# A change to a kernel

A Trainium2 kernel in Tile. Each change is traced through the code before it is run; then its result is given, and at the end why.

## The inputs

From the reference program:

~~~python
D_MODEL = 1024
BATCH = 1
SEQ = 256
DEPTH = 1
CHUNK = 64
LEFT_CHUNKS = 8
BAND = LEFT_CHUNKS + 1
N_HEADS = 16
HEAD_DIM = 64
D_ATTN = N_HEADS * HEAD_DIM
MAX_REL = 128
D_RNN = D_MODEL
N_RG_BLOCKS = 16
RG_BLOCK = D_RNN // N_RG_BLOCKS
CONV_W = 4
RG_C = 8.0
D_FF = ((8 * D_MODEL // 3 + 255) // 256) * 256
IN_COLS = 3 * D_ATTN + 2 * D_RNN + 2 * D_MODEL
EPS = 1e-6
NEG_INF = -1e30
DEPTH_2 = 2
N_A = DEPTH_2 // 2
N_B = DEPTH_2 - N_A
D_FF_2 = ((8 * D_MODEL // 3 + 127) // 128) * 128
FFN_RES_SCALE = 0.5
D_A = 2 * D_MODEL
CHUNK_2 = 128
SGU_GROUPS = 8
SGU_GROUP_DIM = D_A // SGU_GROUPS
SB_HEADS = 16
SB_HEAD_DIM = D_MODEL // SB_HEADS
SB_KV_HEADS = 4
SB_GROUP = SB_HEADS // SB_KV_HEADS
Q_BLOCK = 128
NORM_EPS = 1e-6
LN_EPS = 1e-5
_drawn_inputs = setup_inputs
def setup_inputs(seed=0):
    out = dict(first_inputs(seed))
    for name, value in second_inputs(seed + 1).items():
        if name != "x":
            out[name + "_2"] = value
    return out
def setup_inputs(seed=0):
    import zlib
    import numpy as np
    out = dict(_drawn_inputs(seed))
    spreads = {}
    factors = {'b_merge': 25.842,
     'conv_b': 3.2,
     'b_rg_r': 45.292,
     'b_rg_i': 30.01,
     'ffn_norm_2': 3.855,
     'mix_norm_2': 3.931,
     'a_ln_g_2': 32.289,
     'a_ln_b_2': 32.185,
     'a_b_s_2': 4.838,
     'kv_norm_2': 19.639,
     'final_norm_2': 8.295}
    for name, (base, spread) in spreads.items():
        noise = np.random.default_rng([zlib.crc32(name.encode()), seed]).standard_normal(out[name].shape)
        drawn = base * np.exp(spread * noise) if base else spread * noise
        out[name] = __import__('jax').numpy.asarray(drawn.astype(out[name].dtype))
    for name, factor in factors.items():
        out[name] = (out[name] * factor).astype(out[name].dtype)
    return out
~~~

## The kernel

This version passes the check below. Parts that the changes do not touch are left out, as marked.

~~~python
import numpy as np
import concourse.bacc as bacc
import concourse.bass as bass
import concourse.tile as tile
from concourse import mybir
from concourse.bass_utils import run_bass_kernel_spmd
from concourse.masks import make_identity
F32 = mybir.dt.float32
F32R = mybir.dt.float32r
BF16 = mybir.dt.bfloat16
AF = mybir.ActivationFunctionType
ALU = mybir.AluOpType
AX = mybir.AxisListType.X
PSUM = bass.MemoryType.PSUM
S = 256
D = 1024
FF = 2816
NJ = FF // 128
NEG = -1e30
NB = 8
LA = NB - 1
NRAW = 3
def ffn_plan(n):
    w, o = f"{n}_in", f"{n}_out"
    g = [[("K", w, kp, (0, NJ, 1, NJ + 1)) for kp in pair] for pair in ((0, 1), (2, 3))]
    for kind, i in ffn_order():
        if kind == "G":
            g.append([("A", w, i), ("A", w, NJ + i)])
        else:
            g.append([("R", o, 2 * i), ("R", o, 2 * i + 1)])
    return g
def ffn_order():
    seq, j, r = [("G", 2), ("G", 3), ("G", 4), ("R", 0)], 5, 1
    while j < NJ:
        for _ in range(2):
            if j < NJ:
                seq.append(("G", j))
                j += 1
        seq.append(("R", r))
        r += 1
    return seq + [("R", i) for i in range(r, NJ // 2)]
def kplan(w, cts):
    return [[("K", w, kp, cts) for kp in pair] for pair in ((0, 1), (2, 3))]
def aplan(w, cts):
    return [[("A", w, cts[i]), ("A", w, cts[i + 1])] for i in range(0, len(cts), 2)]
def rplan(w, n):
    return [[("R", w, i), ("R", w, i + 1)] for i in range(0, n, 2)]
# ... lines 48 to 53 left out
    g += kplan("w_in", (16, 17, 18, 19)) + kplan("w_in", (20, 21, 22, 23))
    g += aplan("w_in", (0, 8)) + rplan("rnn_out", 8)
    for j in range(1, 8):
        g += aplan("w_in", (j, 8 + j))
    g += rplan("attn_out", 8)
    g += kplan("w_o", (0, 1, 2, 3)) + kplan("w_o", (4, 5, 6, 7))
    g += ffn_plan("f0")
    g += ffn_plan("f1")
    for c in range(4):
        g += kplan("a_in", tuple(16 + 4 * c + i for i in range(4)))
    g += aplan("a_in", range(16)) + rplan("a_out", 16)
    g += ffn_plan("f2")
    g += ffn_plan("f3")
    g += kplan("kv", (0, 1, 2, 3))
    g += aplan("q2", range(8))
    o = [("K", "o2", kp, tuple(range(4 * half, 4 * half + 4))) for half, kp in O2_ORDER]
    g += [[o[i], o[i + 1]] for i in range(0, 8, 2)]
    g += ffn_plan("f4")
    return g
PLAN = make_plan()
PARAMS = [
    ("norm_mix_g", 8), ("conv_w", 32), ("conv_b", 8), ("b_r", 8), ("b_i", 8), ("lam", 8),
    ("b_merge", 16), ("norm_ffn_g", 8), ("final_norm_g", 8), ("ffn_norm", 32), ("mix_norm", 16),
    ("ln_g", 16), ("ln_b", 16), ("kv_norm", 8), ("final_norm", 8),
]
OFF = {}
NPAR = 0
for _n, _c in PARAMS:
    OFF[_n] = NPAR
    NPAR += _c
class Builder:
    def __init__(self, tc, dram, pools):
        self.tc, self.nc, self.dram = tc, tc.nc, dram
        self.cp, self.rawp, self.hlp, self.accp, self.wkp = pools
        self.ci = 0
        self.preps = 0
        self.loads = 0
        self.raw = {}
        self.hl = {}
        self.gens = []
        self.R = None
        self.rcol = None
    @property
    def gi(self):
        return self.ci // 2
    def take(self):
        h, l = self.hl.pop(self.ci)
        spec = PLAN[self.ci // 2][self.ci % 2]
        self.ci += 1
        return h, l, spec
    def sb(self, name, shape, dt=F32):
        return self.cp.tile(shape, dt, tag=name, name=name)
    def wk(self):
        return self.wkp.tile([128, 2, 256], F32, tag="wk", name="wk")
    def acc(self):
        return self.accp.tile([128, 2, 256], F32, tag="acc", name="acc")
    def load(self):
        g = self.loads
        if g >= len(PLAN):
            return
        self.loads += 1
        self.raw[g] = self.rawp.tile([128, 2048], F32, tag="raw", name="raw")
        self.nc.sync.dma_start(self.raw[g], self.dram["w"][g])
        if g == 4:
            self.nc.sync.dma_start(self.gw, self.dram["gates"])
    def prep(self, pieces=1):
        n = self.preps
        g, c = divmod(n, 2)
        if g >= len(PLAN):
            return
        self.preps += 1
        nc = self.nc
        raw = self.raw[g][:, c * 1024:(c + 1) * 1024]
        h = self.hlp.tile([128, 1024], F32R, tag="h", name="h")
        l = self.hlp.tile([128, 1024], F32R, tag="l", name="l")
        w = 1024 // pieces
        for i in range(pieces):
            s = slice(i * w, (i + 1) * w)
            nc.scalar.activation(h[:, s], raw[:, s], AF.Copy)
            nc.vector.tensor_tensor(l[:, s], raw[:, s], h[:, s].bitcast(F32), op=ALU.subtract)
        self.hl[n] = (h, l)
        if c == 1:
            del self.raw[g]
            if self.loads < g + 1 + NRAW:
                self.load()
    def spawn(self, gen):
        self.gens.append(gen)
    def start(self, gen):
        next(gen)
        self.gens.append(gen)
    def refill(self, most=2):
        ahead = LA if self.ci > 12 else 4
        for _ in range(most):
            if self.preps < self.ci + ahead:
                self.prep()
    def rounds(self, n=2):
        for _ in range(n):
            keep = []
            for g in self.gens:
                try:
                    next(g)
                    keep.append(g)
                except StopIteration:
                    pass
            self.gens = keep
    def drain(self):
        while self.gens:
            self.rounds(1)
    def group(self, kinds, emit, mid=None, end=None, fills=(2, 2)):
        g = self.gi
        assert tuple(c[0:2] for c in PLAN[g]) == kinds, (g, PLAN[g], kinds)
        for c, hook in ((0, mid), (1, end)):
            emit(c, *self.take())
            if hook:
                hook()
            self.rounds()
            self.refill(fills[c])
    def mm(self, out, lhsT, rhs, start, stop):
        self.nc.tensor.matmul(out, lhsT, rhs, start=start, stop=stop, skip_group_check=True)
    def mm3(self, out, wh, wl, xh, xl, start, stop):
        self.mm(out, wh, xh, start, False)
        self.mm(out, wh, xl, False, False)
        self.mm(out, wl, xh, False, stop)
    def pe_k(self, h, l, kp, xs, outs):
        XH, XL = xs
        order = [(kk, o) for kk in range(2) for o in range(4)]
        if kp == 3:
            order = [(kk, o) for o in range(4) for kk in range(2)]
        for kk, o in order:
            k = 2 * kp + kk
            s = slice(kk * 512 + o * 128, kk * 512 + o * 128 + 128)
            self.mm3(outs[o], h[:, s], l[:, s], XH[:, k, :], XL[:, k, :],
                     start=(k == 0 and o % 2 == 0), stop=(k == 7))
    def pe_a(self, h, l, xs, out, first):
        XH, XL = xs
        for k in range(8):
            s = slice(k * 128, k * 128 + 128)
            self.mm3(out, h[:, s], l[:, s], XH[:, k, :], XL[:, k, :], start=(first and k == 0), stop=(k == 7))
    def pe_r(self, h, l, zh, zl, accs, first, last):
        for o in range(8):
            s = slice(o * 128, o * 128 + 128)
            self.mm3(accs[o // 2][:, o % 2, :], h[:, s], l[:, s], zh, zl,
                     start=(first and o % 2 == 0), stop=last)
    def pe_nat(self, h, l, kp, xs, banks):
        XH, XL = xs
        for kk in range(2):
            k = 2 * kp + kk
            s = slice(kk * 512, kk * 512 + 512)
            for t in range(2):
                ts = slice(t * 128, t * 128 + 128)
                out = banks[t].rearrange("p a b -> p (a b)")
                self.mm(out, XH[:, k, ts], h[:, s], k == 0, False)
                self.mm(out, XH[:, k, ts], l[:, s], False, False)
                self.mm(out, XL[:, k, ts], h[:, s], False, k == 7)
    def par(self, name, i, n=1):
        return self.P[:, OFF[name] + i:OFF[name] + i + n]
    def split_h(self, p, src, g, xs):
        for f in range(2):
            k = 2 * p + f
            self.nc.scalar.activation(xs[0][:, k, :], src[p][:, f, :], AF.Copy, scale=self.par(*g(k)))
    def split_l(self, p, src, g, xs):
        for f in range(2):
            k = 2 * p + f
            self.nc.vector.scalar_tensor_tensor(
                xs[1][:, k, :], src[p][:, f, :], self.par(*g(k)), xs[0][:, k, :].bitcast(F32),
                op0=ALU.mult, op1=ALU.subtract)
    def squares(self, src, dst):
        nc = self.nc
        for p in range(4):
            nc.scalar.activation(dst[p], src[p], AF.Square)
        for p in range(1, 4):
            nc.vector.tensor_tensor(dst[0], dst[0], dst[p], op=ALU.add)
        nc.vector.tensor_tensor(dst[0][:, 0, :], dst[0][:, 0, :], dst[0][:, 1, :], op=ALU.add)
    def stat_mm(self, acc, st, col, first):
        for t in range(2):
            self.mm(st[:, 0, col + t:col + t + 1], acc[:, 0, t * 128:(t + 1) * 128], self.ones[:, 0:1], first and t == 0, True)
    def rpow(self, dst, src):
        self.nc.gpsimd.tensor_tensor(dst, src, self.mhalf[:, 0:src.shape[1]], op=ALU.pow)
    def bcast_mm(self, bank, half, col, start):
        for t in range(2):
            self.mm(bank[:, half, t * 128:(t + 1) * 128], col[:, t:t + 1].to_broadcast([128, 128]), self.ident,
                    start and t == 0, True)
    def stats_a(self, pool=None, kv=False):
        nc = self.nc
        self.st = (pool or self.acc)()
        self.R, self.rcol = (self.Rkv, self.rckv) if kv else (self.Rt, self.rc)
        self.stat_mm(self.sq[0], self.st, 0, True)
        nc.vector.tensor_scalar(self.v2, self.st[:, 0, 0:2], 1.0 / D, 1e-6, op0=ALU.mult, op1=ALU.add)
        self.rpow(self.rcol, self.v2)
    def stats_b(self):
        self.bcast_mm(self.st, 1, self.rcol, False)
        self.nc.scalar.activation(self.R, self.st[:, 1, :], AF.Copy)
    def Rpair(self):
        return self.R.unsqueeze(1).to_broadcast([128, 2, 256])
    def mulR(self, dst, bank):
        self.nc.vector.tensor_tensor(dst, bank, self.Rpair(), op=ALU.mult)
    def hl_split(self, src, zh, zl):
        self.nc.scalar.activation(zh, src, AF.Copy)
        self.nc.vector.tensor_tensor(zl, src, zh.bitcast(F32), op=ALU.subtract)
    def resid(self, p, bank, scale):
        if scale == 1.0:
            self.nc.vector.tensor_tensor(self.X[p], bank, self.X[p], op=ALU.add)
        else:
            self.nc.vector.scalar_tensor_tensor(self.X[p], bank, scale, self.X[p], op0=ALU.mult, op1=ALU.add)
    def setup(self):
        nc, dram = self.nc, self.dram
        self.P = self.sb("par", [128, 224])[:, 0:NPAR]
        self.X = [self.sb(f"x{p}", [128, 2, 256]) for p in range(4)]
        self.XS = (self.sb("xh", [128, 8, 256], F32R), self.sb("xl", [128, 8, 256], F32R))
        self.RR = [self.sb(f"rr{i}", [128, 8, 256], F32R) for i in range(4)]
        self.SA = self.sb("sa", [128, 2080])[:, 0:8 * 259]
        self.SL = {c: self.sb("s" + c, [128, 2048]) for c in "bcdfgh"}
        self.ident = self.sb("ident", [128, 128])
        self.ones = self.sb("ones", [128, 128])
        self.mhalf = self.sb("mhalf", [128, 2])
        self.Rt = self.sb("rt", [128, 256])
        self.R1 = self.sb("r1t", [128, 256])
        self.Rkv = self.sb("rkv", [128, 256])
        self.rckv = self.sb("rckv", [128, 16])[:, 0:2]
        self.v2 = self.sb("v2", [128, 2])
        self.rc = self.sb("rc", [128, 2])
        self.tiny = self.sb("tiny", [128, 1])
        self.c8 = self.sb("c8", [128, 8])
        self.nc8 = self.sb("nc8", [128, 8])
        self.half = self.sb("half", [128, 24])
        self.sq = self.view("b", 4)
        nc.scalar.dma_start(self.P, dram["par"])
        x_load = lambda p: nc.sync.dma_start(self.X[p], dram["x"][:, 2 * p:2 * p + 2, :])
        for f in range(2):
            nc.sync.dma_start(self.X[0][:, f, :], dram["x"][:, f, :])
        self.warm_up()
        for g in range(2):
            t = self.rawp.tile([128, 2048], F32, tag="raw", name="raw")
            for c in range(2):
# ... lines 288 to 300 left out
    def warm_up(self):
        nc = self.nc
        nc.vector.memset(self.SL["c"][:, 0:64], 0.0)
        junk = self.SL["c"][:, 0:64].bitcast(BF16)
        bank = self.wk()
        for _ in range(40):
            self.mm(bank[:, 0, 0:128], junk, junk, True, True)
        nc.scalar.preload_act_table_set("exp_and_others")
    def view(self, c, n):
        t = self.SL[c]
        w = 2048 // n
        return [t[:, i * w:(i + 1) * w].rearrange("p (a b) -> p a b", b=256) for i in range(n)]
    def start_k(self, kinds, outs, fills=((2, 2), (2, 2))):
        for gi in range(2):
            self.group(kinds, lambda c, h, l, s: self.pe_k(h, l, s[2], self.XS, outs), fills=fills[gi])
    def block1(self):
        nc, dram = self.nc, self.dram
        SA, SL, RR = self.SA, self.SL, self.RR
# ... lines 319 to 333 left out
        w = ("A", "w_in")
        b = [self.wk(), self.wk()]
        self.start_k((("K", "w_in"),) * 2, [b[0][:, 0, :], b[0][:, 1, :], b[1][:, 0, :], b[1][:, 1, :]])
        def xr_ev(bank, p):
            self.mulR(xr[:, 2 * p:2 * p + 2, 3:259], bank)
            yield
        def a_group(dst_ev, first=None, hold=False):
            bank = self.wk()
            self.group((w, w), lambda c, h, l, s: self.pe_a(h, l, self.XS, bank[:, c, :], c == 0), mid=first,
                       end=None if hold else lambda: self.spawn(dst_ev(bank)))
            return bank
        b.append(a_group(None, self.stats_a, hold=True))
        def first():
            self.stats_b()
            for p in range(3):
                self.spawn(xr_ev(b[p], p))
        a_group(lambda bk: xr_ev(bk, 3), first)
        self.spawn(self.lru(xr, xc, rt, it, gr, gb, ga, gw))
        def mul_ev(dst, p):
            def f(bank):
                self.mulR(dst[:, 2 * p:2 * p + 2, :], bank)
                yield
            return f
# ... lines 357 to 362 left out
        V = SL["c"].rearrange("p (t c) -> p t c", c=1024)
        for cg in range(2):
            banks = [self.wk(), self.wk()]
            def v_ev(banks=banks, cg=cg):
                for t in range(2):
                    nc.scalar.activation(V[:, t, cg * 512:(cg + 1) * 512], banks[t].rearrange("p a b -> p (a b)"),
                                         AF.Copy, scale=self.rcol[:, t:t + 1])
                    yield
# ... lines 371 to 375 left out
        PT = self.carve("b", 1024, 2, 384) + self.carve("d", 1536, 1, 384) + self.carve("f", 1536, 1, 384)
# ... lines 377 to 379 left out
        OH, OL = RR[2], RR[3]
        def att(j, bank, s_alloc, t_alloc):
# ... lines 382 to 391 left out
            for h in range(2):
                ps = s_alloc().rearrange("p a b -> p (a b)")
                sps.append(ps)
                r = slice(64 * h, 64 * h + 64)
                self.mm(ps[:, 0:128], q[r, 0, 0:128], q[r, 1, 0:128], True, True)
                self.mm(ps[:, 128:384], q[r, 0, 128:256], q[r, 1, :], False, True)
            ss = [sS[(2 * j + h) % 4] for h in range(2)]
            sm = [small[:, (2 * j + h) % 4, :] for h in range(2)]
            def bias_add(h):
                nc.vector.scalar_tensor_tensor(ss[h], sps[h][:, 0:384], 0.125, bt[:, h, :], op0=ALU.mult, op1=ALU.add)
            def maxes(h):
                nc.vector.tensor_reduce(sm[h][:, 0:1], ss[h][:, 0:128], AX, ALU.max, negate=True)
                nc.vector.tensor_reduce(sm[h][:, 1:2], ss[h][:, 128:384], AX, ALU.max, negate=True)
            def exps(h):
                nc.scalar.activation(ss[h][:, 0:128], ss[h][:, 0:128], AF.Exp, bias=sm[h][:, 0:1],
                                     accum_out=sm[h][:, 2:3])
                nc.scalar.activation(ss[h][:, 128:384], ss[h][:, 128:384], AF.Exp, bias=sm[h][:, 1:2],
                                     accum_out=sm[h][:, 3:4])
            def norm(h):
                nc.vector.reciprocal(sm[h][:, 4:6], sm[h][:, 2:4])
                nc.vector.tensor_scalar(ss[h][:, 0:128], ss[h][:, 0:128], sm[h][:, 4:5], None, op0=ALU.mult)
                nc.scalar.activation(ss[h][:, 128:384], ss[h][:, 128:384], AF.Copy, scale=sm[h][:, 5:6])
# ... lines 414 to 437 left out
            yield
            ob = self.wk()
            for kt in range(2):
                for h in range(2):
                    r = slice(64 * h, 64 * h + 64)
                    hc = slice((2 * j + h) * 64, (2 * j + h) * 64 + 64)
                    self.mm(ob[r, 0, kt * 128:256], V[:, kt, hc], pts[h][:, kt * 256:kt * 128 + 256], kt == 0, kt == 1)
            self.hl_split(ob[:, 0, :], OH[:, j, :], OL[:, j, :])
            yield
        def qk_group(j):
            pool = self.wk if j in (0, 6, 7) else self.acc
            bank = self.wk()
            self.group((w, w), lambda c, h, l, s: self.pe_a(h, l, self.XS, bank[:, c, :], c == 0),
                       end=lambda: self.start(att(j, bank, pool, pool)),
                       fills=(0, 2))
# ... lines 453 to 458 left out
        def yb_ev():
            for p in range(4):
                sl = slice(2 * p, 2 * p + 2)
                nc.vector.scalar_tensor_tensor(gb[:, sl, :], gb[:, sl, :], 1.0, accs[p], op0=ALU.add, op1=ALU.mult)
                if p % 2:
                    yield
# ... lines 465 to 468 left out
        MH, ML = RR[0], RR[1]
        for r in range(3):
            self.group((("R", "attn_out"),) * 2,
                       lambda c, h, l, s: self.pe_r(h, l, OH[:, s[2], :], OL[:, s[2], :], accs2, s[2] == 0, False))
        def merge(p):
            sl = slice(2 * p, 2 * p + 2)
            nc.vector.scalar_tensor_tensor(ga[:, sl, :], ga[:, sl, :], 1.0, accs2[p], op0=ALU.add, op1=ALU.mult)
            nc.vector.tensor_tensor(ga[:, sl, :], ga[:, sl, :], gb[:, sl, :], op=ALU.add)
            nc.scalar.activation(MH[:, sl, :], ga[:, sl, :], AF.Copy)
        def merge_l(p):
            sl = slice(2 * p, 2 * p + 2)
            nc.vector.tensor_tensor(ML[:, sl, :], ga[:, sl, :], MH[:, sl, :].bitcast(F32), op=ALU.subtract)
# ... lines 481 to 483 left out
        for half in range(2):
            b = [self.wk(), self.wk()]
            outs = [b[0][:, 0, :], b[0][:, 1, :], b[1][:, 0, :], b[1][:, 1, :]]
            def fin(b=b, half=half):
                for i in range(2):
                    p = 2 * half + i
                    self.resid(p, b[i], 0.5)
                    self.split_h(p, self.X, gf, self.XS)
                for i in range(2):
                    self.split_l(2 * half + i, self.X, gf, self.XS)
# ... lines 494 to 498 left out
    def carve(self, c, off, n, w):
        return [self.SL[c][:, off + i * w:off + (i + 1) * w] for i in range(n)]
    def lru(self, xr, xc, rt, it, gr, gb, ga, gw):
        nc, P = self.nc, self.par
        SA, SL, RR = self.SA, self.SL, self.RR
        A2 = SA[:, 0:2048]
        def conv(k):
            nc.scalar.activation(xc[:, k, :], xr[:, k, 0:256], AF.Identity, bias=P("conv_b", k), scale=P("conv_w", k))
            for j in range(1, 4):
                nc.vector.scalar_tensor_tensor(xc[:, k, :], xr[:, k, j:j + 256], P("conv_w", 8 * j + k), xc[:, k, :],
                                               op0=ALU.mult, op1=ALU.add)
        def c_const():
            lam = P("lam", 0, 8)
            t = self.sb("lamt", [128, 4, 8])
            ng, u, q, s = (t[:, i, :] for i in range(4))
            nc.vector.tensor_scalar(ng, lam, -1.0, None, op0=ALU.mult)
            nc.vector.tensor_tensor(u, ng, lam, op=ALU.max)
            nc.scalar.activation(u, u, AF.Exp, scale=-1.0)
            nc.vector.tensor_scalar(q, u, 2.0, None, op0=ALU.add)
            nc.vector.reciprocal(q, q)
            nc.vector.tensor_tensor(s, u, q, op=ALU.mult)
            nc.vector.tensor_tensor(q, s, s, op=ALU.mult)
            nc.vector.tensor_scalar(u, q, 1.0 / 15, 1.0 / 13, op0=ALU.mult, op1=ALU.add)
            for d in (11, 9, 7, 5, 3, 1):
                nc.vector.tensor_tensor(u, u, q, op=ALU.mult)
                nc.vector.tensor_scalar(u, u, 1.0 / d, None, op0=ALU.add)
            nc.vector.tensor_tensor(u, u, s, op=ALU.mult)
            nc.vector.tensor_scalar(ng, ng, 0.0, None, op0=ALU.max)
            nc.vector.scalar_tensor_tensor(u, u, 2.0, ng, op0=ALU.mult, op1=ALU.add)
            nc.vector.tensor_scalar(self.c8, u, 8.0, None, op0=ALU.mult)
            nc.vector.tensor_scalar(self.nc8, u, -8.0, None, op0=ALU.mult)
        c_const()
        nc.vector.tensor_scalar(self.half[:, 0:8], P("b_i", 0, 8), 0.5, None, op0=ALU.mult)
        nc.vector.tensor_scalar(self.half[:, 8:24], P("b_merge", 0, 16), 0.5, None, op0=ALU.mult)
        yield
        for k in range(4):
            conv(k)
            yield
            yield
        for p in range(4):
            banks = [self.acc(), self.acc()]
            for wi in range(2):
                for f in range(2):
                    self.mm(banks[wi][:, f, :], gw[:, wi * 8 + 2 * p + f, :], xc[:, 2 * p + f, :], f == 0, True)
            if p < 2:
                conv(2 * p + 4)
            yield
            for f in range(2):
                k = 2 * p + f
                nc.scalar.activation(rt[:, k, :], banks[0][:, f, :], AF.Sigmoid, bias=P("b_r", k))
            yield
            if p < 2:
                conv(2 * p + 5)
            yield
            for f in range(2):
                k = 2 * p + f
                nc.scalar.activation(it[:, k, :], banks[1][:, f, :], AF.Tanh, bias=self.half[:, k:k + 1], scale=0.5)
            yield
            sl = slice(2 * p, 2 * p + 2)
            nc.vector.scalar_tensor_tensor(it[:, sl, :], it[:, sl, :], 1.0, xc[:, sl, :], op0=ALU.add, op1=ALU.mult)
        yield
        tt, aa = xc, rt
        for k in range(8):
            nc.scalar.activation(tt[:, k, :], rt[:, k, :], AF.Tanh, scale=self.c8[:, k:k + 1])
            if k % 2:
                yield
        for k in range(8):
            nc.scalar.activation(aa[:, k, :], rt[:, k, :], AF.Exp, scale=self.nc8[:, k:k + 1])
            if k % 2:
                yield
        for i in range(2):
            s = slice(i * 1024, (i + 1) * 1024)
            nc.scalar.activation(A2[:, s], SL["c"][:, s], AF.Square)
            yield
            nc.vector.scalar_tensor_tensor(SL["b"][:, s], A2[:, s], 1.0, SL["b"][:, s], op0=ALU.add, op1=ALU.mult)
            yield
        for i in range(2):
            s = slice(i * 1024, (i + 1) * 1024)
            nc.scalar.activation(SL["b"][:, s], SL["b"][:, s], AF.Sqrt, bias=self.tiny)
            yield
            nc.vector.scalar_tensor_tensor(SL["d"][:, s], SL["d"][:, s], 0.5, SL["b"][:, s], op0=ALU.mult, op1=ALU.mult)
            yield
        hh = A2.rearrange("p (a b) -> p a b", b=256)
        for k in range(8):
            nc.vector.tensor_tensor_scan(hh[:, k, :], aa[:, k, :], it[:, k, :], 0.0, op0=ALU.mult, op1=ALU.add)
            if k % 2:
                sl = slice(k - 1, k + 1)
# ... lines 586 to 599 left out
    def tail_group(self, name, ks, zf, accs, fin, fin_l):
# ... lines 601 to 604 left out
        for p in range(4):
            for o in (2 * p, 2 * p + 1):
                for i, k in enumerate(ks):
                    s = slice(o * 128, o * 128 + 128)
                    zh, zl = zf(k)
                    self.mm3(accs[p][:, o % 2, :], hl[i][0][:, s], hl[i][1][:, s], zh, zl, start=False, stop=(i == 1))
            fin(p)
            if p:
                fin_l(p - 1)
        fin_l(3)
        self.rounds(1)
        self.refill()
    def ffn(self, n, fin, fin_l, stats=None, nat=False, more=None):
        nc = self.nc
        a, r = ("A", f"{n}_in"), ("R", f"{n}_out")
        HH, HL = self.RR[0], self.RR[1]
        tmp = [self.SA[:, i * 512:(i + 1) * 512].rearrange("p (a b) -> p a b", b=256) for i in range(4)]
        def ev(j, bank):
            t = tmp[j % 4]
            self.mulR(t, bank)
            yield
            nc.scalar.activation(t[:, 0, :], t[:, 0, :], AF.Silu)
            yield
            if nat:
                nc.vector.scalar_tensor_tensor(t[:, 1, :], t[:, 0, :], 0.5, t[:, 1, :], op0=ALU.mult, op1=ALU.mult)
            else:
                nc.vector.tensor_tensor(t[:, 1, :], t[:, 0, :], t[:, 1, :], op=ALU.mult)
            yield
            self.hl_split(t[:, 1, :], HH[:, j % 8, :], HL[:, j % 8, :])
            yield
        b = [self.wk(), self.wk()]
        self.start_k((("K", f"{n}_in"),) * 2, [b[0][:, 0, :], b[0][:, 1, :], b[1][:, 0, :], b[1][:, 1, :]],
                     ((2, 2), (0, 0)) if more else ((2, 2), (2, 2)))
        sa, sbb = stats or (self.stats_a, self.stats_b)
        def first():
            sbb()
            for j in range(3):
                self.spawn(ev(j, b[j]))
        accs = None
        for kind, i in ffn_order():
            if kind == "G":
                bank = self.wk()
                if i == 2:
                    b.append(bank)
                self.group((a, a), lambda c, h, l, s: self.pe_a(h, l, self.XS, bank[:, c, :], c == 0),
                           mid={2: sa, 3: first}.get(i), fills=(0, 1) if more and i < 4 else (2, 2),
                           end=more if i == 2 else lambda: self.spawn(ev(i, bank)))
            elif i < NJ // 2 - 1:
                if accs is None:
                    accs = self.ffn_accs(nat)
                self.group((r, r), lambda c, h, l, s: (self.pe_rn if nat else self.pe_r)(
                    h, l, HH[:, s[2] % 8, :], HL[:, s[2] % 8, :], accs, not nat and s[2] == 0, False))
        zf = lambda k: (HH[:, k % 8, :], HL[:, k % 8, :])
        if nat:
            self.tail_nat(f"{n}_out", (NJ - 2, NJ - 1), zf, accs, fin)
        else:
            self.tail_group(f"{n}_out", (NJ - 2, NJ - 1), zf, accs, lambda p: fin(p, accs[p]), fin_l)
    def ffn_accs(self, nat):
        accs = [self.acc() for _ in range(4)]
        if nat:
            for b in range(4):
                t, cg = divmod(b, 2)
                for i in range(4):
                    k = 4 * cg + i
                    self.mm(accs[b][:, i // 2, (i % 2) * 128:(i % 2) * 128 + 128],
                            self.X[k // 2][:, k % 2, t * 128:(t + 1) * 128], self.ident, i == 0, False)
        return accs
    def pe_rn(self, h, l, zh, zl, accs, first, last, banks=range(4)):
        for b in banks:
            t, cg = divmod(b, 2)
            out = accs[b].rearrange("p a b -> p (a b)")
            s, ts = slice(cg * 512, cg * 512 + 512), slice(t * 128, t * 128 + 128)
            self.mm(out, zh[:, ts], h[:, s], first, False)
            self.mm(out, zh[:, ts], l[:, s], False, False)
            self.mm(out, zl[:, ts], h[:, s], False, last)
    def tail_nat(self, name, ks, zf, accs, fin):
        g = self.gi
        assert [c[:3] for c in PLAN[g]] == [("R", name, k) for k in ks]
        hl = [self.take()[:2] for c in range(2)]
        self.rounds(1)
        for b in range(4):
            for i, k in enumerate(ks):
                self.pe_rn(hl[i][0], hl[i][1], *zf(k), accs, False, i == 1, (b,))
            fin(b, accs[b])
    def boundary(self, scale, g, xs=None):
        xs = xs or self.XS
        def fin(p, bank):
            self.resid(p, bank, scale)
            self.split_h(p, self.X, g, xs)
        def fin_l(p):
            self.split_l(p, self.X, g, xs)
        return fin, fin_l
    def block2(self):
        nc, dram, P = self.nc, self.dram, self.par
        SA, SL, RR = self.SA, self.SL, self.RR
        XG = self.view("c", 4)
        def fin(p, bank):
            self.resid(p, bank, 1.0)
            for f in range(2):
                k = 2 * p + f
                nc.vector.tensor_scalar(XG[p][:, f, :], self.X[p][:, f, :], P("final_norm_g", k), None, op0=ALU.mult)
            self.split_h(p, XG, lambda k: ("ffn_norm", k), self.XS)
        def fin_l(p):
            self.split_l(p, XG, lambda k: ("ffn_norm", k), self.XS)
        self.ffn("f0", fin, fin_l)
        sq2 = self.view("d", 4)
        self.squares(self.X, self.sq)
        self.squares(XG, sq2)
        r1c = self.sb("r1c", [128, 2])
        s2 = self.sb("s2", [128, 4])
        def early():
            self.st = self.acc()
            self.R, self.rcol = self.Rt, self.rc
            self.stat_mm(self.sq[0], self.st, 0, True)
            nc.vector.tensor_scalar(self.v2, self.st[:, 0, 0:2], 1.0 / D, 1e-6, op0=ALU.mult, op1=ALU.add)
            self.rpow(r1c, self.v2)
        def sa():
            st2 = self.acc()
            self.stat_mm(sq2[0], st2, 2, True)
            nc.vector.tensor_tensor(s2[:, 2:4], st2[:, 0, 2:4], r1c, op=ALU.mult)
            nc.vector.tensor_tensor(s2[:, 2:4], s2[:, 2:4], r1c, op=ALU.mult)
            nc.vector.tensor_scalar(s2[:, 2:4], s2[:, 2:4], 1.0 / D, 1e-6, op0=ALU.mult, op1=ALU.add)
            self.rpow(s2[:, 0:2], s2[:, 2:4])
            nc.vector.tensor_tensor(self.rc, s2[:, 0:2], r1c, op=ALU.mult)
        def sbb():
            self.stats_b()
            st1 = self.acc()
            self.bcast_mm(st1, 0, r1c, True)
            nc.scalar.activation(self.R1, st1[:, 0, :], AF.Copy)
            def mat():
                for _ in range(24):
                    yield
                for p in range(4):
                    nc.vector.tensor_tensor(self.X[p], XG[p], self.R1.unsqueeze(1).to_broadcast([128, 2, 256]),
                                            op=ALU.mult)
                    yield
                    yield
            self.spawn(mat())
        fin, fin_l = self.boundary(0.5, lambda k: ("mix_norm", k))
        self.ffn("f1", fin, fin_l, stats=(early, sbb), more=sa)
        self.squares(self.X, self.sq)
        fin, fin_l = self.boundary(1.0, lambda k: ("ffn_norm", 8 + k))
        self.sgu(fin, fin_l)
        self.squares(self.X, self.sq)
        KX = (RR[2], RR[3])
        fin, fin_l = self.boundary(0.5, lambda k: ("ffn_norm", 16 + k))
        self.ffn("f2", fin, fin_l)
        self.squares(self.X, self.sq)
        def kv_split():
            for p in range(4):
                self.split_h(p, self.X, lambda k: ("kv_norm", k), KX)
                yield
                self.split_l(p, self.X, lambda k: ("kv_norm", k), KX)
                yield
        def sb3():
            self.stats_b()
            self.spawn(kv_split())
        fin, fin_l = self.boundary(0.5, lambda k: ("mix_norm", 8 + k))
        self.ffn("f3", fin, fin_l, stats=(lambda: self.stats_a(kv=True), sb3))
        self.squares(self.X, self.sq)
        Kt = SL["c"][:, 0:512].rearrange("p (a b) -> p a b", b=256)
        Vt = SL["c"][:, 512:1024].rearrange("p (t c) -> p t c", c=256)
        kb, vb = self.acc(), self.acc()
        def kv_emit(c, h, l, s):
            kp = s[2]
            XH, XL = KX
            for kk in range(2):
                k = 2 * kp + kk
                for o in range(2):
                    sl = slice(kk * 512 + o * 128, kk * 512 + o * 128 + 128)
                    self.mm3(kb[:, o, :], h[:, sl], l[:, sl], XH[:, k, :], XL[:, k, :], k == 0 and o == 0, k == 7)
                sl = slice(kk * 512 + 256, kk * 512 + 512)
                for t in range(2):
                    ts = slice(t * 128, t * 128 + 128)
                    self.mm(vb[:, t, :], XH[:, k, ts], h[:, sl], k == 0 and t == 0, False)
                    self.mm(vb[:, t, :], XH[:, k, ts], l[:, sl], False, False)
                    self.mm(vb[:, t, :], XL[:, k, ts], h[:, sl], False, k == 7)
        for gi in range(2):
            self.group((("K", "kv"),) * 2, kv_emit)
        def kv_ev(R=self.R, rcol=self.rcol):
            nc.vector.tensor_tensor(Kt, kb, R.unsqueeze(1).to_broadcast([128, 2, 256]), op=ALU.mult)
            for t in range(2):
                nc.scalar.activation(Vt[:, t, :], vb[:, t, :], AF.Copy, scale=rcol[:, t:t + 1])
            yield
# ... lines 789 to 794 left out
        self.ss = self.sb("ss", [128, 2, 2])
        self.ffn("f4", self.final_bank, None, nat=True)
        assert not self.gens
    def final_bank(self, b, bank):
# ... lines 799 to 817 left out
    def sgu(self, fin, fin_l):
        nc, dram, P = self.nc, self.dram, self.par
        SA, SL, RR = self.SA, self.SL, self.RR
# ... lines 821 to 833 left out
        def row_sums():
            nc.gpsimd.dma_start(bs, dram["bs"].partition_broadcast(128))
            wsf = ws.rearrange("p g t -> p (g t)")
            bk = [self.wk().rearrange("p a b -> p (a b)") for _ in range(2)]
            for i in range(2):
                self.mm(bk[i], self.ones, wsf[:, i * 512:(i + 1) * 512], True, True)
            for i in range(2):
                nc.scalar.activation(rs[:, i * 512:(i + 1) * 512], bk[i], AF.Copy)
# ... lines 842 to 855 left out
                nc.vector.bn_stats(st6[:, t, cg, :], vg[t][:, sl])
            yield
            if cg == 3:
                for t in range(2):
                    nc.vector.bn_aggr(mv[:, t, :], st6[:, t, :, :])
                nc.vector.tensor_scalar(self.v2, mv[:, :, 1:2].rearrange("p a b -> p (a b)"), 1e-5, None, op0=ALU.add)
                self.rpow(rstd, self.v2)
                yield
                for q in range(4):
                    s = slice(q * 512, (q + 1) * 512)
                    for t in range(2):
                        nc.vector.tensor_scalar(vg[t][:, s], vg[t][:, s], mv[:, t, 0:1], rstd[:, t:t + 1],
                                                op0=ALU.subtract, op1=ALU.mult)
                    yield
        for cg in range(4):
            banks = [self.acc(), self.acc()]
            for gi in range(2):
                def mid():
                    if cg == 0 and gi == 0:
                        return
                    if cg == 1 and gi == 0:
                        self.stats_b()
                        self.spawn(row_sums())
                self.group((("K", "a_in"),) * 2, lambda c, h, l, s: self.pe_nat(h, l, s[2], self.XS, banks), mid=mid)
            if cg == 0:
                self.stats_a(self.wk)
            self.spawn(v_ev(banks, cg))
        a = ("A", "a_in")
        def u_ev(bank, p):
            d = u[p // 4][:, 2 * (p % 4):2 * (p % 4) + 2, :]
            self.mulR(d, bank)
            yield
            nc.scalar.activation(d, d, AF.Gelu_apprx_tanh)
            yield
        UH, UL = (RR[0], RR[1]), (RR[2], RR[3])
        def mix(p):
            bank = self.wk()
            for f in range(2):
                c = 2 * p + f
                for t in range(2):
                    self.mm(bank[:, f, t * 128:(t + 1) * 128], vg[t][:, c * 128:(c + 1) * 128], ws[:, p, :],
                            f == 0 and t == 0, True)
            yield
            d = tmp[p % 2]
            for f in range(2):
                c = 2 * p + f
                nc.vector.scalar_tensor_tensor(
                    d[:, f, :].rearrange("p (n t) -> p n t", t=128), bank[:, f, :].rearrange("p (n t) -> p n t", t=128),
                    P("ln_g", c), e1[:, c, :].unsqueeze(1).to_broadcast([128, 2, 128]), op0=ALU.mult, op1=ALU.add)
            uu = u[p // 4][:, 2 * (p % 4):2 * (p % 4) + 2, :]
            nc.vector.tensor_tensor(d, d, uu, op=ALU.mult)
            i = 2 * (p % 4)
            self.hl_split(d, UH[p // 4][:, i:i + 2, :], UL[p // 4][:, i:i + 2, :])
            yield
        for p in range(8):
            bank = self.wk()
            def end():
                self.spawn(u_ev(bank, p))
                if p >= 2:
                    self.spawn(mix(p - 2))
            self.group((a, a), lambda c, h, l, s: self.pe_a(h, l, self.XS, bank[:, c, :], c == 0), end=end)
        accs = [self.acc() for _ in range(4)]
        for r in range(7):
            def mid2():
                if r < 2:
                    self.spawn(mix(6 + r))
            self.group((("R", "a_out"),) * 2,
                       lambda c, h, l, s: self.pe_r(h, l, UH[s[2] // 8][:, s[2] % 8, :], UL[s[2] // 8][:, s[2] % 8, :],
                                                    accs, s[2] == 0, False), mid=mid2)
        self.drain()
        self.tail_group("a_out", (14, 15), lambda k: (UH[1][:, k % 8, :], UL[1][:, k % 8, :]), accs,
                        lambda p: fin(p, accs[p]), fin_l)
    def stick(self, Kt, Vt, fin, fin_l):
        nc = self.nc
        SL, RR = self.SL, self.RR
        q = SL["d"].rearrange("p (a b) -> p a b", b=256)
        flat = lambda t: t.rearrange("p a b -> p (a b)")
        two = lambda c: [v.rearrange("p (h c) -> p h c", h=2) for v in self.carve(c, 0, 2, 768)]
        t1, sp, ex = two("f"), two("g"), two("h")
        sh, sl = ([flat(r)[:, i * 1024:(i + 1) * 1024].rearrange("p (h c) -> p h c", h=2) for i in range(2)]
                  for r in RR[2:4])
        OH, OL = RR[0], RR[1]
        a = ("A", "q2")
        mask2 = self.maskb.unsqueeze(1).to_broadcast([128, 2, 128])
        ends = lambda v, w: v.rearrange("p (b t) -> p b t", t=128)[:, 0:w:w - 1, :]
        rows = [slice(64 * h, 64 * h + 64) for h in range(2)]
        zs = {}
        def scores(T):
            kp, i = T // 4, T % 2
            pool = self.acc if T % 3 == 1 else self.wk
            z = zs[T] = [flat(pool()) for _ in range(2)]
            for h, r in enumerate(rows):
                self.mm(z[h][:, 0:256], Kt[r, kp, 0:128], q[r, T, :], True, False)
            for h, r in enumerate(rows):
                self.mm(z[h][:, 256:384], Kt[r, kp, 128:256], q[r, T, 128:256], False, False)
            for h in range(2):
                self.mm(ends(z[h][:, 0:384], 3), self.identb, mask2, False, False)
            for h in range(2):
                nc.scalar.activation(t1[i][:, h, :], z[h][:, 0:384], AF.Abs)
            nc.scalar.activation(t1[i], t1[i], AF.Exp, scale=-1.0)
            nc.scalar.activation(t1[i], t1[i], AF.Ln, bias=1.0)
        def softplus(T):
            i, z = T % 2, zs[T]
            for h in range(2):
                nc.vector.scalar_tensor_tensor(sp[i][:, h, :], z[h][:, 0:384], 0.0, t1[i][:, h, :], op0=ALU.max, op1=ALU.add)
            nc.vector.tensor_copy(sh[i][:, :, 128:512], sp[i])
            nc.vector.tensor_tensor(sl[i][:, :, 128:512], sp[i], sh[i][:, :, 128:512].bitcast(F32), op=ALU.subtract)
        def sums(T):
            i, z = T % 2, zs[T]
            for n, s in enumerate((sh[i], sl[i])):
                for h in range(2):
                    self.mm(z[h][:, 0:384], self.ntri, s[:, h, 128:512], False, False)
                for h in range(2):
                    self.mm(z[h][:, 0:256].rearrange("p (b t) -> p b t", t=128), self.nones, ends(s[:, h, :], 4),
                            False, n == 1)
            for h in range(2):
                nc.scalar.activation(ex[i][:, h, :], z[h][:, 0:384], AF.Exp)
        def values(T):
            kp, i = T // 4, T % 2
            ob = zs[T][0][:, 0:256]
            for kt in range(2):
                for h, r in enumerate(rows):
                    hc = slice((2 * kp + h) * 64, (2 * kp + h) * 64 + 64)
                    self.mm(ob[r, kt * 128:256], Vt[:, kt, hc], ex[i][:, h, kt * 256:kt * 128 + 256], kt == 0, kt == 1)
            nc.scalar.activation(OH[:, T, :], ob, AF.Copy)
        def values_l(T):
            ob = zs.pop(T)[0][:, 0:256]
            nc.vector.tensor_tensor(OL[:, T, :], ob, OH[:, T, :].bitcast(F32), op=ALU.subtract)
        def q_ev(bank, p):
            nc.vector.scalar_tensor_tensor(q[:, 2 * p:2 * p + 2, :], bank, 0.125, self.Rpair(), op0=ALU.mult, op1=ALU.mult)
            yield
        self.stats_a(self.wk)
        at = lambda f, T: f(T) if 0 <= T < 8 else None
        ob = [None, None]
        wo = [None, None]
        def q_work(T):
# ... lines 992 to 994 left out
            for half in range(2):
                for k in range(4 * half, 4 * half + 4):
                    s = slice(k * 128, k * 128 + 128)
                    self.mm3(ob[0][:, T % 2, :], h[:, s], l[:, s], self.XS[0][:, k, :], self.XS[1][:, k, :],
                             start=(T % 2 == 0 and k == 0), stop=(k == 7))
                if half and T % 2:
                    self.spawn(q_ev(ob[0], T // 2))
                    self.rounds(1)
# ... lines 1003 to 1005 left out
        def o_work(half, kp):
            h, l, spec = self.take()
            assert spec[:3] == ("K", "o2", kp)
            if kp == 0:
                wo[half] = [self.acc(), self.acc()] if half == 0 else [self.wk(), self.wk()]
            for kk in range(2):
                k = 2 * kp + kk
                for o in range(4):
                    s = slice(kk * 512 + o * 128, kk * 512 + o * 128 + 128)
                    self.mm3(wo[half][o // 2][:, o % 2, :], h[:, s], l[:, s], OH[:, k, :], OL[:, k, :],
                             start=(k == 0 and o % 2 == 0), stop=(k == 7))
                if kk and kp == 3:
                    for i in range(2):
                        fin(2 * half + i, wo[half][i])
# ... lines 1020 to 1024 left out
        def steps():
            for T in range(8):
                yield from q_work(T)
            for half, kp in O2_ORDER:
                yield from o_work(half, kp)
# ... lines 1030 to 1049 left out
    def stick_consts(self):
# ... lines 1051 to 1053 left out
        t = [self.SL["g"][:, i * 128:(i + 1) * 128] for i in range(2)]
        self.identb = self.sb("identb", [128, 128], BF16)
        self.maskb = self.sb("maskb", [128, 128], BF16)
        nc.gpsimd.memset(t[0], -1.0)
        nc.vector.tensor_copy(self.nones, t[0])
        make_identity(nc, self.identb)
        nc.gpsimd.affine_select(out=t[1], in_=t[0], pattern=[[-1, 128]], compare_op=ALU.is_ge, fill=0.0,
                                base=0, channel_multiplier=1)
# ... lines 1062 to 1065 left out
def build(tc, dram):
    with tc.manual_schedule(), \
            tc.tile_pool(name="const", bufs=1) as cp, \
            tc.tile_pool(name="raw", bufs=NRAW) as rawp, \
            tc.tile_pool(name="hl", bufs=NB) as hlp, \
            tc.tile_pool(name="accp", bufs=4, space=PSUM) as accp, \
            tc.tile_pool(name="wkp", bufs=4, space=PSUM) as wkp:
# ... lines 1073 to 1078 left out
def stick_order():
    cols = []
    for T in range(8):
        kp, t = divmod(T, 4)
        for h in (2 * kp * 4 + t, (2 * kp + 1) * 4 + t):
            cols.extend(range(h * 64, h * 64 + 64))
    return np.array(cols)
# ... lines 1086 to 1109 left out
def lay_params(i):
    src = {
        "norm_mix_g": i["norm_mix_g"], "conv_w": i["conv_w"], "conv_b": i["conv_b"], "b_r": i["b_rg_r"],
        "b_i": i["b_rg_i"], "lam": i["rg_lambda"], "b_merge": i["b_merge"], "norm_ffn_g": i["norm_ffn_g"],
        "final_norm_g": i["final_norm_g"], "ffn_norm": i["ffn_norm_2"], "mix_norm": i["mix_norm_2"],
        "ln_g": i["a_ln_g_2"], "ln_b": i["a_ln_b_2"], "kv_norm": i["kv_norm_2"], "final_norm": i["final_norm_2"],
    }
    return np.ascontiguousarray(
        np.concatenate([np.asarray(src[n]).reshape(c, 128) for n, c in PARAMS], 0).T)
def lay_bias(table):
    t = np.arange(128)
    d0 = t[:, None] - t[None, :]
    d1 = d0 + 128
    idx = np.concatenate([d0, d1, d0], 1)
    idx = np.clip(idx, -128, 128) + 128
    b = np.asarray(table)[:, idx]
    return np.ascontiguousarray(b.reshape(8, 2, 128, 384).transpose(0, 2, 1, 3))
def lay_gates(wr, wi):
    out = np.zeros((128, 16, 128), np.asarray(wr).dtype)
    for n, w in enumerate((np.asarray(wr), np.asarray(wi))):
        for k in range(8):
            out[0:64, n * 8 + k, 0:64] = w[2 * k]
            out[64:128, n * 8 + k, 64:128] = w[2 * k + 1]
    return out
def lay_tokens(x):
    return np.ascontiguousarray(np.asarray(x).reshape(S, 8, 128).transpose(2, 1, 0))
def kernel(**inputs):
# ... lines 1137 to 1146 left out
    }
    nc = bacc.Bacc("TRN2", target_bir_lowering=False, num_devices=1)
    dram = {n: nc.dram_tensor(n, a.shape, mybir.dt.from_np(a.dtype), kind="ExternalInput").ap()
            for n, a in arrays.items()}
    dram["out"] = nc.dram_tensor("out", (S, D), F32, kind="ExternalOutput").ap()
# ... lines 1152 to 1156 left out
~~~

## The check

Each version is built for the chip and then run in the instruction-level simulator with its race detector on. The run must end, and the outputs must be finite and agree with the reference within bounds. A version can fail by a data race, a semaphore race, a deadlock, NaN or inf, wrong values, a read of memory that it has not written, or a refusal by the build. The simulator fills memory that was never written with NaN and refuses most reads of bytes that still belong to an earlier tile. Tile gives a tile its slot at its first write; tiles of one tag take their slots in the order in which the code first writes them, while other ready work may be reordered; a deadlock over slots is found when the kernel is built.

## Change 1, to the kernel above

~~~diff
--- before.py
+++ after.py
@@ -93,6 +93,7 @@
         self.gens = []
         self.R = None
         self.rcol = None
+        self.due = False
     @property
     def gi(self):
         return self.ci // 2
@@ -186,6 +187,9 @@
                      start=(k == 0 and o % 2 == 0), stop=(k == 7))
     def pe_a(self, h, l, xs, out, first):
         XH, XL = xs
+        if first and self.due:
+            self.nudge(out[:, 0:32], True)
+            self.due = False
         for k in range(8):
             s = slice(k * 128, k * 128 + 128)
             self.mm3(out, h[:, s], l[:, s], XH[:, k, :], XL[:, k, :], start=(first and k == 0), stop=(k == 7))
@@ -233,6 +237,8 @@
         for t in range(2):
             self.mm(bank[:, half, t * 128:(t + 1) * 128], col[:, t:t + 1].to_broadcast([128, 128]), self.ident,
                     start and t == 0, True)
+    def nudge(self, out, start=False):
+        self.mm(out, self.identb[0:64, :], self.identb[0:64, 0:32], start, True)
     def stats_a(self, pool=None, kv=False):
         nc = self.nc
         self.st = (pool or self.acc)()
@@ -242,6 +248,7 @@
         self.rpow(self.rcol, self.v2)
     def stats_b(self):
         self.bcast_mm(self.st, 1, self.rcol, False)
+        self.nudge(self.st[:, 0, 64:96])
         self.nc.scalar.activation(self.R, self.st[:, 1, :], AF.Copy)
     def Rpair(self):
         return self.R.unsqueeze(1).to_broadcast([128, 2, 256])
@@ -540,6 +547,7 @@
             for wi in range(2):
                 for f in range(2):
                     self.mm(banks[wi][:, f, :], gw[:, wi * 8 + 2 * p + f, :], xc[:, 2 * p + f, :], f == 0, True)
+            self.due = p == 3
             if p < 2:
                 conv(2 * p + 4)
             yield
@@ -644,6 +652,7 @@
         for kind, i in ffn_order():
             if kind == "G":
                 bank = self.wk()
+                self.due = i == 5
                 if i == 2:
                     b.append(bank)
                 self.group((a, a), lambda c, h, l, s: self.pe_a(h, l, self.XS, bank[:, c, :], c == 0),
@@ -730,6 +739,7 @@
             self.stats_b()
             st1 = self.acc()
             self.bcast_mm(st1, 0, r1c, True)
+            self.nudge(st1[:, 1, 0:32])
             nc.scalar.activation(self.R1, st1[:, 0, :], AF.Copy)
             def mat():
                 for _ in range(24):
@@ -895,6 +905,8 @@
                 for t in range(2):
                     self.mm(bank[:, f, t * 128:(t + 1) * 128], vg[t][:, c * 128:(c + 1) * 128], ws[:, p, :],
                             f == 0 and t == 0, True)
+            if p == 7:
+                self.nudge(self.wk()[:, 0, 0:32], True)
             yield
             d = tmp[p % 2]
             for f in range(2):
~~~

### Trace

1. The hunks.
 - `__init__`: flag `self.due = False`; no memory.
 - `pe_a`: if `first and self.due`, a matmul into `out[:, 0:32]` of the caller's bank with start=True, then the flag is cleared.
 - `nudge`: lhsT `identb[0:64, :]` (64x128), rhs `identb[0:64, 0:32]`, output 128x32.
 - `stats_b`: nudge into `st[:, 0, 64:96]`, start=False, before the copy to `R`.
 - `lru`: `due` set when p == 3.
 - `ffn`: `due = i == 5` per "G" entry.
 - `sbb`: nudge into `st1[:, 1, 0:32]`, start=False.
 - `mix`: for p == 7 an extra `wk` tile, nudged with start=True, never read.

2. Operand legality. Contraction is 64 partitions starting at 0 on both sides, M = 128, N = 32, both BF16. The output is 128 bytes per partition of fp32 inside one 2 KiB bank. TensorE writing PSUM is legal, and the matmul goes through `mm` with `skip_group_check=True`.

3. Who writes `identb`? `self.identb = self.sb("identb", [128, 128], BF16)` followed by `make_identity(nc, self.identb)` fills all of it, in `stick_consts`. The first nudge comes in `stats_b` from block1's `first()`. The call of `stick_consts` stands in left-out lines, so whether it precedes block1 is not shown. This stays a residual risk. If it precedes, Tile orders the read after that write; nothing else printed rewrites `identb`.

4. Does the `stats_b` nudge damage the statistics? `stat_mm` opens the bank with start=True at t=0 and M=128, so all four quadrants' bits are cleared, then columns 0 and 1 are set. `bcast_mm(self.st, 1, self.rcol, False)` sets columns 256..511. Columns 64..95 therefore have clear bits, and start=False overwrites them, clearing nothing. The Trainium skill's PSUM page states this overwrite for a clear bit. The copy reads only `st[:, 1, :]`, so the values of `R` stand.

5. Bank conflict there? DVE reads `st[:, 0, 0:2]` for `v2`; `rpow` makes `rcol` from it, and the broadcast needs `rcol`, so that read is over before PE returns. In `early`, the chain runs through `r1c` to `rc`. ACT's copy follows the nudge in code and shares the bank, so Tile makes it wait. This closes.

6. Row tiles: the PSUM page warns of TensorE writes from different row tiles into one bank. The nudge uses rows 0..63; its neighbours in `st`, `st1` and the `pe_a` bank contract over 128 rows, which include those. Disjoint row halves in one bank would be needed for overlap. The rows-64 matmuls in `att` and `scores` go to other live banks, and their banks pass on only after their readers. This closes.

7. `pe_a` by trips. c=0: the nudge is the bank's first write, start=True; then k=0 with start=True clears the bits and overwrites columns 0..255, including 0..31. c=1: `first` is False, so no clearing strikes the half already summed. For i=5 the flag is set before `group`, used at c=0 and dropped; i=6 sets it False. From `lru`, `rounds()` runs after an emit, so the flag waits for a later c=0. MATMULs complete in program order, so the junk cannot land late.

8. `st1`: `bcast_mm(st1, 0, r1c, True)` clears the bank and writes columns 0..255. The nudge fills 256..287, and `R1` copies only half 0. This closes.

9. Does the extra `wk` deadlock? Four slots; the order near the end is bank 7, mix 5, mix 6, mix 7, extra. The extra takes bank 7's slot, whose reader is `mulR` in `u_ev`, spawned at p=7 and emitted in the rounds right after. `mix(7)` starts at r=1, later. That DVE read needs no later PE work. The tile's only accessor is the nudge, so it frees next; f2's first two `wk` tiles take the slots of mix 5 and mix 6, whose reads the rounds emit beforehand. No cycle forms.

10. Weighing. No output byte depends on nudge data. The riskiest new access is the start=False write into the live `st` bank, closed by the cleared bits from `stat_mm` and the copy's range `st[:, 1, :]`. The unseen place of `stick_consts` is the remaining doubt; the forecast is a pass.

Verdict before the run: it passes the check (chance of passing: 77 in 100).

### Result

The version passed the check. It also gave the right result on a Trainium2 chip.

## Why change 1 passed

A near version read memory that it had not written, or went out of bounds:

~~~text
RuntimeError: Attempt to read data for psum tensor wk_956 (id: 21) accessed memory that's potentially conflicting with
  - wk_645 (line 108, 
~~~

From that version to this one:

~~~diff
--- before.py
+++ after.py
@@ -189,5 +189,5 @@
         XH, XL = xs
         if first and self.due:
-            self.nudge(out[:, 0:32])
+            self.nudge(out[:, 0:32], True)
             self.due = False
         for k in range(8):
@@ -238,6 +238,6 @@
             self.mm(bank[:, half, t * 128:(t + 1) * 128], col[:, t:t + 1].to_broadcast([128, 128]), self.ident,
                     start and t == 0, True)
-    def nudge(self, out):
-        self.mm(out, self.identb[0:64, :], self.identb[0:64, 0:32], False, True)
+    def nudge(self, out, start=False):
+        self.mm(out, self.identb[0:64, :], self.identb[0:64, 0:32], start, True)
     def stats_a(self, pool=None, kv=False):
         nc = self.nc
@@ -907,5 +907,5 @@
                             f == 0 and t == 0, True)
             if p == 7:
-                self.nudge(self.wk()[:, 0, 0:32])
+                self.nudge(self.wk()[:, 0, 0:32], True)
             yield
             d = tmp[p % 2]
~~~

The easiest place to break is the first write of a new PSUM tile. `wk()` hands out a slot whose bank earlier `wk` tiles have used, and earlier matmuls can leave `has_written` set there. The Trainium skill's PSUM page gives the deciding rule: a matmul without `first_mm` adds where the bit is set and overwrites where it is clear, so on a set bit it uses the old contents.

The near version's `nudge` always passed `False`. In `pe_a` it ran before the `start=(first and k == 0)` matmul, and in `mix` it was the only write to a fresh tile. Its message names a read for `wk_956` that meets `wk_645`, an earlier tile; likely one of these two sites, since the message does not say which. Here both pass `True`, so the bits are cleared and columns 0..31 are overwritten without a read. In `pe_a` the k == 0 matmul then clears and overwrites again.

The two calls that keep the default are not first writes. `stat_mm` opens `st` with start=True before columns 64..95 are nudged, and `bcast_mm(st1, 0, r1c, True)` opens `st1` before columns 256..287. Their bits are clear, and neither `self.st[:, 1, :]` nor `st1[:, 0, :]` covers the nudged columns.

The trace in hindsight. Steps 4, 7 and 8 decided it: clear bits under the two start=False nudges, start=True as the first write in `pe_a`, and copies that never read the nudged columns. The gap is one of weight: step 10 ranks the `st` write as riskiest, while the near version's message concerns a `wk` tile. Step 9 examined the extra tile in `mix` for deadlock only and did not ask what start=False would have read there. Step 3 left open whether `stick_consts` runs before the first `stats_b`; that rested on left-out lines, and the pass settles it, as it does the slot question of step 9.

To carry over. When a change adds a filler matmul to PSUM, check for each call whether it is the first write of a fresh tile; if so, and earlier matmuls can have left `has_written` set there, it needs start=True even when nothing reads its result, and if not and it passes start=False, check that an earlier start=True in that bank left its columns' bits clear.
